# A change to a kernel

A Trainium2 kernel in Tile. Each change is traced through the code before it is run; then its result is given, and at the end why.

## The inputs

From the reference program:

~~~python
D_MODEL = 1024
BATCH = 1
SEQ = 512
DEPTH = 2
DEC_BATCH = 8
DEC_SEQ = 8
PAST_LEN = 256
PAGE_SIZE = 128
RET_HEADS = 4
RET_DK = 128
RET_DV = 128
RET_CHUNK = 128
RET_THETA = 10000.0
ATT_HEADS = 8
ATT_KV_HEADS = 2
ATT_HEAD_DIM = 64
ATT_GROUP = ATT_HEADS // ATT_KV_HEADS
ROPE_THETA = 500000.0
ROPE_DIM = ATT_HEAD_DIM // 4
IDX_HEADS = 4
IDX_DIM = 64
IDX_ROPE_DIM = IDX_DIM // 4
TOPK_MAX = 256
Q_BLOCK = 128
PLE_DIM = 256
NORM_EPS = 1e-6
GN_EPS = 1e-5
SPLIT_SIZES = (RET_HEADS * RET_DK, RET_HEADS * RET_DK, RET_HEADS * RET_DV, RET_HEADS * RET_DV,
               ATT_HEADS * ATT_HEAD_DIM, ATT_KV_HEADS * ATT_HEAD_DIM, ATT_KV_HEADS * ATT_HEAD_DIM,
               ATT_HEADS * ATT_HEAD_DIM, IDX_HEADS * IDX_DIM, IDX_DIM, IDX_HEADS, D_MODEL, D_MODEL)
IN_WIDTH = sum(SPLIT_SIZES)
kernel_name = "hybrid_retention_dsa_decode_step"
_drawn_inputs = setup_inputs
def setup_inputs(seed: int = 0) -> dict:
    key = jax.random.key(seed)
    ks = jax.random.split(key, 20)
    n_pages = PAST_LEN // PAGE_SIZE
    n_used = DEC_BATCH * n_pages
    n_pool = n_used + n_used // 4
    f32 = jnp.float32
    nrm = lambda k, s, sc: jax.random.normal(k, s, f32) * sc
    x_prompt = nrm(ks[0], (BATCH, SEQ, D_MODEL), 1.0)
    x_sample = nrm(ks[1], (DEC_BATCH, DEC_SEQ, D_MODEL), 1.0)
    cache_k = nrm(ks[2], (DEPTH, n_pool, PAGE_SIZE, ATT_KV_HEADS, ATT_HEAD_DIM), 1.0)
    cache_v = nrm(ks[3], (DEPTH, n_pool, PAGE_SIZE, ATT_KV_HEADS, ATT_HEAD_DIM), 1.0)
    cache_idx_k = nrm(ks[4], (DEPTH, n_pool, PAGE_SIZE, IDX_DIM), 1.0)
    state_ret = nrm(ks[5], (DEPTH, DEC_BATCH, RET_HEADS, RET_DK, RET_DV), 0.5)
    perm = jax.random.permutation(ks[6], n_pool)[:n_used]
    page_table = perm.reshape(DEC_BATCH, n_pages).astype(jnp.int32)
    p_prompt = nrm(ks[7], (DEPTH, BATCH, SEQ, PLE_DIM), 1.0)
    p_sample = nrm(ks[8], (DEPTH, DEC_BATCH, DEC_SEQ, PLE_DIM), 1.0)
    norm_gain = 1.0 + nrm(ks[9], (DEPTH, D_MODEL), 0.1)
    w_in = nrm(ks[10], (DEPTH, D_MODEL, IN_WIDTH), D_MODEL ** -0.5)
    q_norm_gain = 1.0 + nrm(ks[11], (DEPTH, ATT_HEAD_DIM), 0.1)
    k_norm_gain = 1.0 + nrm(ks[12], (DEPTH, ATT_HEAD_DIM), 0.1)
    w_o_ret = nrm(ks[13], (DEPTH, RET_HEADS * RET_DV, D_MODEL), (RET_HEADS * RET_DV) ** -0.5)
    w_o_att = nrm(ks[14], (DEPTH, ATT_HEADS * ATT_HEAD_DIM, D_MODEL), (ATT_HEADS * ATT_HEAD_DIM) ** -0.5)
    w_out = nrm(ks[15], (DEPTH, D_MODEL, D_MODEL), D_MODEL ** -0.5)
    w_ple_gate = nrm(ks[16], (DEPTH, D_MODEL, D_MODEL), D_MODEL ** -0.5)
    w_ple_proj = nrm(ks[17], (DEPTH, PLE_DIM, D_MODEL), PLE_DIM ** -0.5)
    return {"x_prompt": x_prompt, "x_sample": x_sample, "cache_k": cache_k, "cache_v": cache_v,
            "cache_idx_k": cache_idx_k, "state_ret": state_ret, "page_table": page_table,
            "p_prompt": p_prompt, "p_sample": p_sample, "norm_gain": norm_gain, "w_in": w_in,
            "q_norm_gain": q_norm_gain, "k_norm_gain": k_norm_gain, "w_o_ret": w_o_ret,
            "w_o_att": w_o_att, "w_out": w_out, "w_ple_gate": w_ple_gate, "w_ple_proj": w_ple_proj}
def setup_inputs(seed=0):
    import zlib
    import numpy as np
    out = dict(_drawn_inputs(seed))
    spreads = {}
    factors = {'q_norm_gain': 6.437}
    for name, (base, spread) in spreads.items():
        noise = np.random.default_rng([zlib.crc32(name.encode()), seed]).standard_normal(out[name].shape)
        drawn = base * np.exp(spread * noise) if base else spread * noise
        out[name] = __import__('jax').numpy.asarray(drawn.astype(out[name].dtype))
    for name, factor in factors.items():
        out[name] = (out[name] * factor).astype(out[name].dtype)
    return out
~~~

## The kernel

This version passes the check below. Parts that the changes do not touch are left out, as marked.

~~~python
import math
from contextlib import ExitStack
import numpy as np
import concourse.bass as bass
import concourse.tile as tile
from concourse import mybir
from concourse.bass import ds
from concourse._compat import with_exitstack
FT = mybir.dt.float32
FR = mybir.dt.float32r
BF = mybir.dt.bfloat16
I32 = mybir.dt.int32
AF = mybir.ActivationFunctionType
OP = mybir.AluOpType
AX = mybir.AxisListType
PSUM = bass.MemoryType.PSUM
D = 1024
KT = D // 128
NP = 512
NS = 64
T = NP + NS
TH = T // 2
TX = T + NS
DEPTH = 2
N_POOL = 20
BIG = float(2.0 ** 100)
REPL = -float(2.0 ** 126)
RET_EPS = 1e-5
EPS = 1e-6
TOPK_P = 128
TOPK_S = 66
LS = 320
CONSTS = {}
def _const_layout():
    off = 0
    for name, w in (("ident", 128), ("tri", 128), ("arope", 5 * 32), ("cb", 256),
                    ("dv", 16), ("dq", 16), ("dvs", 4), ("dqs", 4), ("mkg", 32), ("blk", NS), ("cbs", NS),
                    ("es", 256), ("es2", 2 * NS), ("hsel", 4)):
        CONSTS[name] = (off, w)
        off += w
    return off
NCONST = _const_layout()
def _const_array():
    f = np.float32
    a = np.zeros((128, NCONST), f)
    def put(name, v, rows=128):
        o, w = CONSTS[name]
        a[:rows, o:o + w] = np.asarray(v, f).reshape(rows, w)
# ... lines 49 to 51 left out
    pos = np.concatenate([np.arange(NP), np.tile(256 + np.arange(8), 8)]).astype(f)
# ... lines 53 to 85 left out
TRACE = None
class Op:
    __slots__ = ("eng", "fn", "a", "k", "outs", "ins", "dur", "dep", "idx")
    def __init__(self, eng, fn, name, a, k):
        self.eng, self.fn, self.a, self.k = eng, fn, a, k
        aps = [x for x in list(a) + list(k.values()) if isinstance(x, bass.AP)]
        out = k.get("out", a[0] if a else None)
        acc = k.get("accum_out")
        self.outs = [_box(x) for x in (out, acc) if x is not None]
        self.ins = [_box(x) for x in aps if x is not out and x is not acc]
        self.dur = _duration(eng, name, out, aps, a, k)
def _val(x):
    return x() if callable(x) else x
def _box(ap):
    span = 1 + sum(s * (n - 1) for s, n in list(ap.ap)[1:])
    t = ap.tensor
    if ap.space in (bass.MemoryType.SB, PSUM):
        row = list(ap.ap)[0][0] or 1
        p0 = _val(ap.start_partition)
        c0 = ap.offset % row if row > 1 else 0
        return t.name, p0, p0 + _val(ap.partition_size), c0, c0 + span
    first = list(ap.ap)[0]
    return t.name, 0, 1, ap.offset, ap.offset + span + first[0] * (first[1] - 1)
def _free(ap):
    n = 1
    for s, c in list(ap.ap)[1:]:
        n *= c
    return n
def _duration(eng, name, out, aps, a, k):
    n = max(_free(x) for x in aps)
    psum = any(x.space == PSUM for x in aps[1:])
    if eng == "PE":
        if name == "transpose":
            return 0.110
        lhs = aps[1]
        if lhs.dtype == FT:
            if _free(lhs) <= 32:
                return 0.030 + n * 0.4e-3
            return 4 * max(n, 64) / 2.4e3 * (0.55 if _free(lhs) <= 64 else 1.0)
        return max(n, 64) / 2.4e3 + 0.003
    if eng == "DVE":
        if name == "memset":
            return (n + 8) / 0.96e3
        ptr = sum(1 for x in aps[1:] if _free(x) == 1 and n > 4 and x.space != PSUM)
        if name in ("tensor_scalar", "tensor_copy") and not psum and all(x.dtype == FT for x in aps[:2]):
            return (n / 2 + 66) / 0.96e3 + 0.062 * min(ptr, 2)
        return (n + 64) / 0.96e3 + 0.062 * min(ptr, 2)
    if eng == "ACT":
        ptr = sum(1 for x in aps[1:] if _free(x) == 1 and n > 1)
        return (n + (61 if psum else 112)) / 1.2e3 + 0.093 * min(ptr, 2)
    if eng == "POOL":
        return 0.3 + 0.165 * n
    return 0.06
class Slots:
    def __init__(self, items):
        self.free = list(items)
        self.queue = []
class Get:
    def __init__(self, slots):
        self.slots = slots
class Event:
    def __init__(self, n=1):
        self.n = n
        self.queue = []
class Engine:
    def __init__(self, eng, obj):
        self._eng, self._obj = eng, obj
    def __getattr__(self, name):
        fn = getattr(self._obj, name)
        return lambda *a, **k: Op(self._eng, fn, name, a, k)
class Streams:
    HOP = {("DVE", "DVE"): 0.13, ("ACT", "ACT"): 0.13, ("POOL", "POOL"): 0.1, ("PE", "PE"): 0.0, ("SP", "SP"): 0.0,
           ("ACT", "PE"): 0.23, ("DVE", "PE"): 0.21, ("PE", "DVE"): 0.2, ("PE", "ACT"): 0.2, ("POOL", "DVE"): 0.07,
           ("POOL", "ACT"): 0.07, ("DVE", "POOL"): 0.2}
    def __init__(self):
        self.clock = dict.fromkeys(("PE", "DVE", "ACT", "POOL", "SP"), 0.0)
        self.dma = 0.0
        self.log = {}
        self.heads = []
        self.run = []
        self.count = 0
    def spawn(self, gen, prio):
        self.count += 1
        self.run.append(([gen, prio, self.count, None, 0.0], None))
    def put(self, slots, item):
        if slots.queue:
            self.run.append((slots.queue.pop(0), item))
        else:
            slots.free.append(item)
    def set(self, ev):
        ev.n -= 1
        if ev.n == 0:
            for st in ev.queue:
                self.run.append((st, None))
            ev.queue = []
    def _advance(self, st, value):
        gen = st[0]
        while True:
            try:
                x = gen.send(value)
            except StopIteration:
                return
            value = None
            if isinstance(x, Op):
                st[3] = x
                st[4] = self._ready(x)
                self.heads.append(st)
                return
            if isinstance(x, Get):
                if x.slots.free:
                    value = x.slots.free.pop(0)
                    continue
                x.slots.queue.append(st)
                return
            if x.n > 0:
                x.queue.append(st)
                return
    def _ready(self, op):
        t = 0.0
        op.dep = None
        for boxes, w in ((op.ins, False), (op.outs, True)):
            for name, p0, p1, c0, c1 in boxes:
                for e in self.log.get(name, ()):
                    if (w or e[6]) and e[0] < p1 and p0 < e[1] and e[2] < c1 and c0 < e[3]:
                        r = e[4] + self.HOP.get((e[5], op.eng), 0.15)
                        if r > t:
                            t, op.dep = r, e[7]
        return t
    def _note(self, op, end):
        low = min(self.clock["PE"], self.clock["DVE"], self.clock["ACT"]) - 5.0
        for boxes, w in ((op.ins, False), (op.outs, True)):
            for name, p0, p1, c0, c1 in boxes:
                es = self.log.get(name, [])
                if len(es) > 8:
                    es = [e for e in es if e[4] > low]
                if w:
                    es = [e for e in es if not (e[0] >= p0 and e[1] <= p1 and e[2] >= c0 and e[3] <= c1
                                                and e[5] == op.eng)]
                es.append((p0, p1, c0, c1, end, op.eng, w, op.idx))
                self.log[name] = es
    def go(self):
        clock = self.clock
        while True:
            while self.run:
                st, value = self.run.pop(0)
                self._advance(st, value)
            if not self.heads:
                return
            best = None
            for i, st in enumerate(self.heads):
                key = (max(clock[st[3].eng], st[4]), st[1], st[2])
                if best is None or key < best[0]:
                    best = (key, i)
            st = self.heads.pop(best[1])
            op = st[3]
            start = best[0][0]
            ins = op.fn(*op.a, **op.k)
            end = start + op.dur
            if TRACE is not None:
                TRACE.append((ins, op.eng, start, end, op.dep))
            op.idx = len(TRACE) - 1 if TRACE is not None else 0
            clock[op.eng] = end
            if op.eng == "SP":
                size = _val((op.a[0] if op.a else op.k["out"]).nbytes)
                self.dma = max(self.dma, start) + size / 0.3e6
                end = self.dma + 2.0
            self._note(op, end)
            self._advance(st, None)
@with_exitstack
def tile_hybrid_decoder(ctx: ExitStack, tc: tile.TileContext, A, O):
    nc = tc.nc
    ctx.enter_context(tc.manual_schedule())
    K = Streams()
    V, S, PE, SP, G = (Engine(n, o) for n, o in (("DVE", nc.vector), ("ACT", nc.scalar), ("PE", nc.tensor),
                                                 ("SP", nc.sync), ("POOL", nc.gpsimd)))
    lg = [math.log1p(-(2.0 ** (-5 - h))) for h in range(4)]
    cp = ctx.enter_context(tc.tile_pool(name="cp", bufs=1))
    xp = ctx.enter_context(tc.tile_pool(name="xp", bufs=2))
    dp = ctx.enter_context(tc.tile_pool(name="dp", bufs=1, space=bass.MemoryType.DRAM))
    pb = ctx.enter_context(tc.tile_pool(name="pb", bufs=1, space=PSUM))
    def slots(pool, name, shape, dtype, n):
        return Slots([pool.tile(shape, dtype, name=f"{name}{i}") for i in range(n)])
    BANK = {n: slots(pb, n, [128, 512], FT, c) for n, c in BANKS.items()}
    home = {id(b): s for s in BANK.values() for b in s.free}
    def free(ps):
        K.put(home[id(ps)], ps)
    cst = cp.tile([128, NCONST], FT, name="cst")
    def con(name, rows=128):
        o, w = CONSTS[name]
        return cst[:rows, o:o + w]
    def bc(ap, shape):
        return ap.to_broadcast(shape)
    def r3(ap, a):
        return ap.rearrange("p (a b) -> p a b", a=a)
    def flat(ap):
        return ap.rearrange("p a b -> p (a b)")
    ident = con("ident")
    esb = cp.tile([128, 256], BF, name="esb")
    ones = cp.tile([128, 1], FT, name="ones")
    mh = cp.tile([128, 8], FT, name="mh")
    pt = cp.tile([1, 16], I32, name="pt")
    gn = cp.tile([128, DEPTH, KT], FT, name="gn")
    gqk = cp.tile([128, DEPTH, 2, 64], FT, name="gqk")
    R = cp.tile([128, T], FT, name="R")
    rcol = cp.tile([128, 8], FT, name="rcol")
    rot = cp.tile([128, 2 * T], FT, name="rot")
    cosr, sinr = rot[:, 0:T], rot[:, T:2 * T]
    ssq = rot[:, 0:TX]
    xd = dp.tile([128, KT, T], FT, name="xd")
    WST = slots(cp, "wst", [128, 1024], FT, 2)
    WHI = slots(cp, "whi", [128, 1024], FR, 3)
    WLO = slots(cp, "wlo", [128, 1024], FR, 3)
    misc = cp.tile([128, 4 * T], FT, name="misc")
    RSM = slots(cp, "rsm", [128, 8], FT, 3)
    pages = []
    def setup():
        yield SP.dma_start(gn, A["norm_gain"])
        yield V.memset(ones, 1.0)
        yield V.memset(mh, -0.5)
    def setup2():
        yield SP.dma_start(cst, A["consts"])
        yield SP.dma_start(pt, A["page_table"])
        yield SP.dma_start(gqk.rearrange("p a b c -> p (a b c)"),
                           bass.AP(tensor=A["qk_gain"].tensor, offset=A["qk_gain"].offset,
                                   ap=[[0, 128], [1, DEPTH * 128]]))
        yield V.tensor_copy(esb, con("es"))
        for i in range(16):
            pages.append(nc.sync.value_load(pt[0:1, i:i + 1], min_val=0, max_val=N_POOL - 1))
        K.set(ready)
    ready = Event()
    W = {}
    class Unit:
        def __init__(self, srcs):
            self.srcs, self.parts, self.ev = srcs, [], Event(len(srcs))
            self.evs = [Event() for _ in srcs]
    def plan(l):
        def b(key, n, per):
            src = A[key[0]][l] if len(key) == 1 else A[key[0]][l, key[1]]
            return [(src[:, k * n:min(KT, k + per) * n], (min(KT, k + per) - k) * n) for k in range(0, KT, per)]
        def a(i):
            return [(A["wa"][l, i], 1024)]
        for st in PLAN:
            name, i = st[0], st[1:]
            if name == "kx":
                srcs = b(("wk",), 320, 3)
            elif name == "iq":
                srcs = b(("wq",), 260, 3)
            elif name in ("rv", "aq"):
                srcs = b(("wb", i[0] + (0 if name == "rv" else 2)), 256, 4)
            elif name in A_UNITS:
                srcs = a(A_UNITS[name] + i[0])
            elif name == "wo":
                srcs = [(A["wo"][l, i[0], i[1]], 1024)]
            elif name == "pp":
                srcs = [(A["wpp"][l, i[0]], 1024)]
            else:
                continue
            u = Unit(srcs)
            W[(l,) + st] = u
            yield u
    stage_ev = {}
    def load_weights(units):
        for n, (u, src, size) in enumerate(units):
            t = yield Get(WST)
            yield SP.dma_start(t[:, :size], src)
            K.spawn(convert(u, t, size, stage_ev[n], stage_ev[n + 1]), 1)
    def convert(u, t, size, prev, done):
        yield prev
        hi = yield Get(WHI)
        lo = yield Get(WLO)
        yield S.activation(hi[:, :size], t[:, :size], AF.Copy)
        yield V.tensor_tensor(lo[:, :size], t[:, :size], hi[:, :size].bitcast(FT), OP.subtract)
        K.put(WST, t)
        K.set(u.evs[len(u.parts)])
        u.parts.append((hi, lo))
        K.set(u.ev)
        K.set(done)
    def drop(u):
        for hi, lo in u.parts:
            K.put(WHI, hi)
            K.put(WLO, lo)
    def proj_a(u, off, mv, nk, evac, prio=0):
        yield u.ev
        hi, lo = u.parts[0]
        mhi, mlo = mv
        n = 3 * nk
        for a in range(2):
            cs = slice(a * TH, (a + 1) * TH)
            ps = yield Get(BANK["pm"])
            i = 0
            for k in range(nk):
                c = off + k * 128
                for ww, m in ((hi, mhi), (hi, mlo), (lo, mhi)):
                    yield PE.matmul(ps[:, :TH], ww[:, c:c + 128], m[:, k, cs], start=i == 0, stop=i == n - 1)
                    i += 1
            K.spawn(evac(ps, cs), prio)
    def proj_b(u, n, per, xh, xl, tiles, evac):
        yield u.ev
        for j in tiles:
            ps = yield Get(BANK["pm"])
            for k in range(KT):
                o = (k % per) * n
                hi, lo = (w[:, o:o + n] for w in u.parts[k // per])
                if j < 4:
                    c = slice(j * 128, (j + 1) * 128)
                    terms = ((xh[:, k, c], hi), (xl[:, k, c], hi), (xh[:, k, c], lo))
                else:
                    terms = ((xh[:, k, NP:TX], hi), (xh[:, k, NP:TX], lo))
                for i, (x, w) in enumerate(terms):
                    yield PE.matmul(ps[:, :n], x, w, start=k == 0 and i == 0,
                                    stop=k == KT - 1 and i == len(terms) - 1)
            K.spawn(evac(j, ps), 0)
        drop(u)
    def proj_kx(u, xh, xl, evs):
        banks = []
        for name in ("oT", "acc", "tq", "pm", "pm"):
            banks.append((yield Get(BANK[name])))
        for i in range(0, KT, 3):
            yield u.evs[i // 3]
            for k in range(i, min(KT, i + 3)):
                yield evs[k]
                for j, ps in enumerate(banks):
                    hi, lo = (w[:, (k - i) * 320:(k - i + 1) * 320] for w in u.parts[i // 3])
                    if j < 4:
                        c = slice(j * 128, (j + 1) * 128)
                        terms = ((xh[:, k, c], hi), (xl[:, k, c], hi), (xh[:, k, c], lo))
                    else:
                        terms = ((xh[:, k, NP:TX], hi), (xh[:, k, NP:TX], lo))
                    for n, (x, w) in enumerate(terms):
                        yield PE.matmul(ps[:, :320], x, w, start=k == 0 and n == 0,
                                        stop=k == KT - 1 and n == len(terms) - 1)
        drop(u)
        return banks
    def split(hi, lo, x):
        yield S.activation(hi, x, AF.Copy)
        yield V.tensor_tensor(lo, x, hi.bitcast(FT), OP.subtract)
    def then(gen, ev):
        yield from gen
        K.set(ev)
    def rsqrt(dst, src, scale, eps):
        n, w = src.shape
        m = yield Get(RSM)
        yield V.tensor_scalar(m[:n, :w], src, scale, eps, op0=OP.mult, op1=OP.add)
        yield G.tensor_tensor(dst, m[:n, :w], mh[:n, :w], OP.pow)
        K.put(RSM, m)
    def put_x(x, k, l, xh, xl, zs, first):
        yield S.activation(xh[:, k, :T], x, AF.Copy, scale=gn[:, l, k:k + 1])
        yield V.scalar_tensor_tensor(xl[:, k, :], x, gn[:, l, k:k + 1], xh[:, k, :T].bitcast(FT),
                                     op0=OP.mult, op1=OP.subtract)
        yield S.activation(xh[:, k, T:TX], xl[:, k, NP:T].bitcast(FT), AF.Copy)
        if k == 0:
            yield S.activation(ssq[:, :T], x, AF.Square)
            K.set(first)
        else:
            yield first
            sq = yield Get(zs)
            yield S.activation(sq, x, AF.Square)
            yield V.tensor_tensor(ssq[:, :T], ssq[:, :T], sq, OP.add)
            K.put(zs, sq)
    def zslots(n0, n1):
        return Slots([misc[:, i * T:(i + 1) * T] for i in range(n0, n1)])
    def layer(l, xh, xl, kxb):
        mv = (xh, xl)
        sides = []
        def side(gen, prio, *events):
            ev = Event()
            def wrap():
                yield from gen
                for e in events:
                    K.set(e)
                K.set(ev)
            sides.append(ev)
            K.spawn(wrap(), prio)
        e_r, e_rr = Event(), Event()
        e_q = {(j, u): Event() for j in range(5) for u in range(2)}
# ... lines 461 to 467 left out
        sg = tc.tile_pool(name="sg", bufs=1, reuse_waits="tile")
        sgp = sg.__enter__()
        silz = [sgp.tile([128, 4, T], FT, name=f"silz{i}") for i in range(2)]
        atc = tc.tile_pool(name="at", bufs=1, reuse_waits="tile")
        at = atc.__enter__()
        raw = [xp.tile([128, KT * TX], FT, name="xh"), xp.tile([128, KT * T], FT, name="xl")]
# ... lines 474 to 478 left out
        kdh = at.tile([128, 3, NP], FR, name="kdh")
        kdl = at.tile([128, 3, NP], FR, name="kdl")
        kts = r3(raw[1][:, ro + 2048:ro + 2176], 2)
        qss = at.tile([128, 8, 4, 8], FT, name="qss")
        sc4 = at.tile([NS, LS], FT, name="sc4")
        sb4 = at.tile([128, LS], BF, name="sb4")
# ... lines 485 to 487 left out
        ZT = Slots([(raw[0][:NS, 4448:4768], raw[0][:NS, 4768:5088])])
        KD = Slots([misc[:, 0:512]])
        QQ = Slots([misc[:, 512 + i * 256:768 + i * 256] for i in range(3)])
        SQ = Slots([misc[:, 1280 + i * 256:1536 + i * 256] for i in range(2)])
        KK = Slots([misc[:, 1792 + i * 192:1984 + i * 192] for i in range(2)])
        RP = Slots([r3(x, 2) for x in (misc[:, 2176:2304], at.tile([128, 128], FT, name="rp"))])
        SM = slots(at, "sm", [128, 16], FT, 6)
        IQS = slots(at, "iqs", [128, 4, 128], FR, 2)
        QS = slots(at, "qs", [128, 4, 128], FR, 5)
        T2 = slots(at, "t2k", [128, 512], FT, 5)
        S4 = slots(at, "s4", [128, 8, 128], FT, 2)
        KV = slots(at, "kv", [128, 8, 256], FT, 1)
        TB = slots(at, "tb", [128, TH], FT, 2)
        SO = slots(at, "so", [128, 128], FT, 2)
        GS = slots(at, "gs", [128, 36], FT, 2)
        def stats():
            yield V.memset(ssq[:, T:], 1.0)
            ps = yield Get(BANK["tr"])
            for j in range(5):
                yield PE.matmul(ps[:, j:j + 1], ssq[:, j * 128:(j + 1) * 128], ones, start=True, stop=True)
            yield from rsqrt(rcol[:, :5], ps[:, :5], 1.0 / D, EPS)
            K.put(BANK["tr"], ps)
            K.set(e_r)
            yield ready
            ps = yield Get(BANK["tr"])
            for j in range(4):
                yield PE.transpose(ps[:, j * 128:(j + 1) * 128], bc(rcol[:, j:j + 1], [128, 128]), ident)
            yield S.activation(R[:, :NP], ps, AF.Copy)
            K.put(BANK["tr"], ps)
            ps = yield Get(BANK["tr"])
            yield PE.transpose(ps[:, :128], bc(rcol[:, 4:5], [128, 128]), ident)
            yield S.activation(R[:, NP:], ps[:, :NS], AF.Copy)
            K.put(BANK["tr"], ps)
            yield SP.dma_start(rot, A["rot"])
# ... lines 522 to 524 left out
        def pull(j, ps, n):
            if j < 4:
                return ps[:, :n], 128, None
            z = yield Get(ZT)
            yield S.activation(z[0][:, :n], ps[NS:, :n], AF.Copy)
            yield V.tensor_tensor(z[1][:, :n], ps[:NS, :n], z[0][:, :n], OP.add)
            free(ps)
            return z[1][:, :n], NS, z
        def pulled(j, ps, z):
            if j < 4:
                free(ps)
            else:
                K.put(ZT, z)
        def rope(x, j, n, H):
            rp = yield Get(RP)
            ra = r3(rp[:, 0], 4)
            rb = r3(rp[:, 1], 4)
            t = r3(con("arope", n), 5)[:, j]
            yield V.tensor_tensor(ra[:n, :H], x[:, :, 0:16], bc(t[:, None, 0:16], [n, H, 16]), OP.mult)
            yield V.tensor_tensor(rb[:n, :H, 0:8], x[:, :, 8:16], bc(t[:, None, 16:24], [n, H, 8]), OP.mult)
            yield V.tensor_tensor(rb[:n, :H, 8:16], x[:, :, 0:8], bc(t[:, None, 24:32], [n, H, 8]), OP.mult)
            yield V.tensor_tensor(x[:, :, 0:16], ra[:n, :H], rb[:n, :H], OP.add)
            K.put(RP, rp)
        def headnorm(x, sq, n, H):
            sm = yield Get(SM)
            ss, rs = sm[:n, 0:H], sm[:n, 8:8 + H]
            yield V.tensor_reduce(ss, sq, AX.X, OP.add)
            yield from rsqrt(rs, ss, 1.0 / 64, EPS)
            yield V.tensor_tensor(x, x, bc(rs[:, :, None], [n, H, 64]), OP.mult)
            K.put(SM, sm)
        def kx(j, ps):
            yield ready
            yield e_r
            src, n, z = yield from pull(j, ps, 320)
            r = rcol[:n, j:j + 1]
            kkt = yield Get(KK)
            kk = r3(kkt[:n], 3)
            yield S.activation(kkt[:n], src[:, 0:192], AF.Copy, scale=r)
            yield S.activation(av[:n, j], src[:, 192:320], AF.Copy, scale=r)
            pulled(j, ps, z)
            kv = kk[:, 1:3]
# ... lines 566 to 575 left out
            if j < 4:
# ... lines 577 to 581 left out
                yield from split(kdh[:, :, rows], kdl[:, :, rows], r3(b[:, :384], 3))
            else:
                yield V.memset(kdt[:NS, 64:128], 0.0)
                yield V.tensor_copy(kdt[:NS, 0:64], kk[:, 0])
                yield PE.transpose(b[:, 0:NS], kdt[:NS, 0:128], ident[:NS, :NS])
                yield PE.transpose(b[:, NS:2 * NS], flat(kv), ident[:NS, :NS])
                K.put(KD, kdt)
                yield S.activation(flat(kts), b[:, :2 * NS], AF.Copy)
            K.put(BANK["ta"], b)
            K.set(e_kt[j])
# ... lines 592 to 596 left out
        def cross_split(dst, ps):
            d = dst.rearrange("p (a b) t -> p a b t", b=2)
            yield S.activation(d[0:64, :, 0, :], ps[0:64], AF.Copy)
            yield V.tensor_tensor(d[64:128, :, 0, :], ps[0:64], d[0:64, :, 0, :].bitcast(FT), OP.subtract)
            yield S.activation(d[64:128, :, 1, :], ps[64:128], AF.Copy)
            yield V.tensor_tensor(d[0:64, :, 1, :], ps[64:128], d[64:128, :, 1, :].bitcast(FT), OP.subtract)
        iqt = {}
        def iqx(j, ps):
            yield e_r
            src, n, z = yield from pull(j, ps, 260)
            r = rcol[:n, j:j + 1]
            qt = yield Get(QQ)
            iq = r3(qt[:n], 4)
            yield S.activation(qt[:n], src[:, 0:256], AF.Copy, scale=r)
            yield V.tensor_scalar(iwt[:n, j], src[:, 256:260], r, 1.0 / 16, op0=OP.mult, op1=OP.mult)
            pulled(j, ps, z)
            yield from rope(iq, j, n, 4)
            if j < 4:
# ... lines 615 to 620 left out
                yield from cross_split(q, r3(b[:, :256], 2))
            else:
                kdt = yield Get(KD)
                b = yield Get(BANK["ta"])
# ... lines 625 to 634 left out
        def topk(x, n, k):
            for i in range(0, k, 8):
                m = yield Get(SM)
                m8 = m[:n, 0:8]
                yield V.max(m8, x)
                if k - i < 8:
                    yield V.memset(m8[:, k - i:8], REPL)
                yield V.match_replace(x, m8, x, REPL)
                K.put(SM, m)
        def indexer(j):
# ... lines 645 to 647 left out
            L = (j + 1) * 128
            s = scs[j]
            for h in range(4):
# ... lines 651 to 659 left out
                if h == 0:
                    yield V.tensor_scalar(s[:, :L - 128], rl[:, :L - 128], w, None, op0=OP.mult)
                    yield V.scalar_tensor_tensor(s[:, L - 128:], rl[:, L - 128:], w, con("cb")[:, 0:128],
                                                 op0=OP.mult, op1=OP.add)
                else:
                    yield V.scalar_tensor_tensor(s, rl, w, s, op0=OP.mult, op1=OP.add)
                K.put(T2, t)
# ... lines 667 to 669 left out
        def indexer_s():
# ... lines 671 to 689 left out
            for g in range(2):
# ... lines 691 to 701 left out
                rl = t[:, :LS]
                yield V.tensor_scalar(rl, ps, 0.0, wsel[:, g:g + 1], op0=OP.max, op1=OP.mult)
                K.put(BANK["tq"], b)
                yield PE.matmul(psc, con("es2")[:, g * NS:(g + 1) * NS], rl, start=g == 0, stop=g == 1)
                K.put(T2, t)
            K.put(S4, kt)
            yield S.activation(sc4[:, :256], psc[:, :256], AF.Copy)
            yield V.tensor_tensor(sc4[:, 256:], psc[:, 256:], con("cbs", NS), OP.add)
            K.put(BANK["acc"], bs)
# ... lines 711 to 714 left out
        def aqx(u):
            def evac(j, ps):
                yield e_r
                src, n, z = yield from pull(j, ps, 256)
                r = rcol[:n, j:j + 1]
                qt = yield Get(QQ)
                q = r3(qt[:n], 4)
# ... lines 722 to 729 left out
                if j < 4:
# ... lines 731 to 735 left out
                    yield from cross_split(qst[j, u], r3(b[:, :256], 2))
                else:
                    b = yield Get(BANK["ta"])
                    for i in range(2):
# ... lines 740 to 747 left out
        def softmax(ps, bias, P, bank):
            sm = yield Get(SM)
            mx, s = sm[:, 0:1], sm[:, 8:9]
            if bias is None:
                yield V.tensor_reduce(mx, ps, AX.X, OP.max)
                yield V.tensor_scalar(mx, mx, -0.125, None, op0=OP.mult)
                yield S.activation(P, ps, AF.Exp, bias=mx, scale=0.125, accum_out=s)
                K.put(BANK["tq"], bank)
            else:
                yield V.tensor_tensor_reduce(out=P, in0=ps, in1=bias, scale=-0.125, scalar=3.0e38, op0=OP.add,
                                             op1=OP.min, accum_out=mx)
                K.put(BANK["tq"], bank)
                yield S.activation(P, P, AF.Exp, bias=mx, scale=-1.0, accum_out=s)
            yield V.reciprocal(s, s)
            yield S.activation(P, P, AF.Copy, scale=s)
            K.put(SM, sm)
        def head(j, u, g, kv, oT, done):
            L = max(256, (j + 1) * 128)
            bias = con("cb") if j == 0 else scs[j]
            q = qst[j, u][:, (g % 2) * 2 + kv]
            P = yield Get(T2)
# ... lines 769 to 773 left out
            PT = yield Get(T2)
            pT = yield Get(BANK["ta"])
            W_ = (j + 1) * 128
            for k in range(j + 1):
                yield PE.transpose(pT[:, k * 128:(k + 1) * 128], P[:, k * 128:(k + 1) * 128], ident)
            K.put(T2, P)
            yield S.activation(PT[:, :W_], pT[:, :W_], AF.Copy)
            K.put(BANK["ta"], pT)
            for k in range(j + 1):
# ... lines 783 to 787 left out
        HD = Slots([None] * HEADS_IN_FLIGHT)
        def attend():
            yield e_k
            for j in range(4):
# ... lines 792 to 795 left out
                for u in range(2):
                    yield e_q[j, u]
                    for g in (2 * u, 2 * u + 1):
                        for kv in range(2):
                            yield Get(HD)
                            K.spawn(head(j, u, g, kv, oT, done), 3)
                yield done
                for u in range(2):
# ... lines 804 to 808 left out
        def attend_s():
# ... lines 810 to 812 left out
            for g in range(2):
# ... lines 814 to 820 left out
                for kv in range(2):
                    hb = slice(kv * 64, kv * 64 + 64)
                    P = yield Get(T2)
# ... lines 824 to 834 left out
                    PT = yield Get(T2)
# ... lines 836 to 839 left out
                    K.put(T2, P)
                    yield S.activation(PT[:, :256], pT[:, :256], AF.Copy)
                    yield S.activation(PT[:NS, 256:384], pT[:NS, 256:384], AF.Copy)
                    K.put(BANK["ta"], pT)
                    o = oS[:, kv * 64:(kv + 1) * 64]
# ... lines 845 to 853 left out
                so = yield Get(SO)
                yield S.activation(so, oS[:, :128], AF.Copy)
                K.put(BANK["oT"], oS)
                pT = yield Get(BANK["ta"])
# ... lines 858 to 863 left out
        def rvx(u):
            def evac(j, ps):
                yield e_r
                src, n, z = yield from pull(j, ps, 256)
                r = rcol[:n, j:j + 1]
                d = r3(con("dv"), 4)[:, j] if j < 4 else con("dvs", NS)
                yield V.scalar_tensor_tensor(r3(vr[:n, j, u * 256:(u + 1) * 256], 2), r3(src, 2), r,
                                             bc(d[:, u * 2:u * 2 + 2, None], [n, 2, 128]), op0=OP.mult, op1=OP.mult)
                pulled(j, ps, z)
                K.set(e_v)
            return evac
        def views(h):
            t = {}
            o = (h % 2) * (2 * T + 32)
            for name, w in (("qT", T + 32), ("kT", T)):
                t[name] = raw[1][:, o:o + w]
                o += w
            o = 2560
            for name, w in (("kn", 640), ("S", 384), ("ins", 96), ("os", 256), ("inn", 512)):
                t[name] = raw[0][:, o:o + w]
                o += w
            return t
# ... lines 886 to 900 left out
        def silu(dst, ev):
            def evac(ps, cs):
                yield e_rr
                d = dst[:, cs]
                yield V.tensor_tensor(d, ps[:, :TH], R[:, cs], OP.mult)
                K.put(BANK["pm"], ps)
                th = yield Get(TB)
                yield S.activation(th, d, AF.Tanh, scale=0.5)
                yield V.scalar_tensor_tensor(d, th, 1.0, d, op0=OP.add, op1=OP.mult)
                K.put(TB, th)
                K.set(ev)
            return evac
        def group_norm(o, n):
            gs = yield Get(GS)
            st, mvt, rs = r3(gs[:, 0:24], 4), r3(gs[:, 24:32], 4), gs[:, 32:36]
            for c in range(n):
                yield V.bn_stats(st[:, c], o[:, c])
            for c in range(n):
                yield V.bn_aggr(mvt[:, c], st[:, c])
            yield from rsqrt(rs[:, :n], mvt[:, :n, 1], 1.0, RET_EPS)
            for c in range(n):
                yield V.tensor_scalar(o[:, c], o[:, c], mvt[:, c, 0:1], rs[:, c:c + 1],
                                      op0=OP.subtract, op1=OP.mult)
            K.put(GS, gs)
        e_kns = {h: Event() for h in range(4)}
        PRV = Slots([None])
        SRV = Slots([None])
        def ret_p(h, t):
# ... lines 929 to 940 left out
            for c in range(4):
                cc = slice(c * 128, (c + 1) * 128)
                yield PE.transpose(pk[:, cc], kT[:, cc], ident)
            yield S.activation(kn[:, :512], pk, AF.Copy)
            K.put(BANK["tr"], pk)
            pS = yield Get(BANK["acc"])
            for c in range(4):
                cc = slice(c * 128, (c + 1) * 128)
                yield PE.matmul(pS[:, :128], kn[:, cc], vr[:, c, hc], start=c == 0, stop=True, skip_group_check=True)
                if c < 3:
                    yield S.activation(t["S"][:, cc], pS[:, :128], AF.Copy)
            so = yield Get(SO)
            yield S.activation(so, pS[:, :128], AF.Copy, scale=math.exp(NP * lg[h]))
            K.put(BANK["acc"], pS)
            po = yield Get(BANK["acc"])
# ... lines 956 to 974 left out
        def ret_s(h, t):
# ... lines 976 to 988 left out
            yield V.tensor_tensor(ins[:NS, :NS], b[:NS, :NS], con("blk", NS), OP.mult)
            yield S.activation(kns, b[:NS, 128:256], AF.Copy)
            K.put(BANK["tr"], b)
            vs = vr[:NS, 4, hc]
# ... lines 993 to 1033 left out
        U = lambda *st: W[(l,) + st]
        zt = {}
        la = None
        for st in PLAN:
            name, i = st[0], st[1:]
            if name == "kx":
                for j in range(5):
                    K.spawn(kx(j, kxb[j]), 0)
            elif name == "iq":
                yield from proj_b(U("iq"), 260, 3, xh, xl, (1, 4, 2, 3), iqx)
# ... lines 1044 to 1047 left out
            elif name == "az":
                yield from proj_a(U(*st), 0, mv, KT, silu(silz[1][:, i[0]], e_az))
                drop(U(*st))
            elif name in ("rq", "rk", "rz"):
                h = i[0]
                t = views(h)
                if name == "rz":
                    ev = silu(silz[0][:, h], e_h[h])
                else:
                    ev = ropeT(t["qT" if name == "rq" else "kT"], e_h[h], e_hd[h - 2] if h > 1 else None)
                yield from proj_a(U(*st), 0, mv, KT, ev)
                drop(U(*st))
                if name == "rz":
                    side(ret_p(h, t), 4)
                    side(ret_s(h, t), 5)
            elif name in ("gr", "ga"):
                if name == "gr" and i[0] == 0:
                    for e in list(e_q.values()) + list(e_iq.values()) + [e_k, e_rr]:
                        yield e
                    ZS = zslots(0, 4)
                z = yield Get(ZS)
                zt[st] = z
                def gate(z):
                    def evac(ps, cs):
                        yield V.tensor_tensor(z[:, cs], ps[:, :TH], R[:, cs], OP.mult)
                        K.put(BANK["pm"], ps)
                        yield S.activation(z[:, cs], z[:, cs], AF.Tanh, scale=0.5)
                    return evac
                yield from proj_a(U(*st), 0, mv, KT, gate(z))
                drop(U(*st))
            elif name == "wo":
                continue
            elif name == "merge":
                d = i[0]
                if la is None:
# ... lines 1083 to 1085 left out
                    yh = xp.tile([128, KT, TX], FR, name="xh")
                    yl = xp.tile([128, KT, T], FR, name="xl")
                    lac = tc.tile_pool(name="la", bufs=1, reuse_waits="tile")
                    la = lac.__enter__()
                    oh = [la.tile([128, 4, T], FR, name=f"oh{x}") for x in range(2)]
                    ol = [la.tile([128, 4, T], FR, name=f"ol{x}") for x in range(2)]
                    e_o = [Event(4), Event(4)]
                    for x in range(2):
                        for c in range(4):
                            K.spawn(then(split(oh[x][:, c], ol[x][:, c], silz[x][:, c]), e_o[x]), 0)
                    e_m = Event(KT)
                th = [zt["gr", d], zt["ga", d]]
                def mul(z, ev):
                    def evac(ps, cs):
                        yield V.scalar_tensor_tensor(z[:, cs], z[:, cs], 1.0, ps[:, :TH], op0=OP.add, op1=OP.mult)
                        K.put(BANK["pm"], ps)
                        K.set(ev)
                    return evac
                def fin(d, th, ev):
                    yield ev
                    yield V.tensor_tensor(th[0], th[0], th[1], OP.add)
                    K.put(ZS, th[1])
                    yield from split(yh[:, d, :T], yl[:, d], th[0])
                    K.put(ZS, th[0])
                    K.set(e_m)
                ev = Event(4)
                for x in range(2):
# ... lines 1113 to 1115 left out
                    if d % 2:
                        drop(u)
                K.spawn(fin(d, th, ev), 0)
        yield e_m
        lac.__exit__(None, None, None)
        sg.__exit__(None, None, None)
        y = (yh, yl)
        lbc = tc.tile_pool(name="lb", bufs=1, reuse_waits="tile")
        lb = lbc.__enter__()
        xa = lb.tile([128, KT, T], FT, name="xa")
        pp = lb.tile([128, KT, T], FT, name="pp")
        ph = lb.tile([128, 2, T], FR, name="ph")
        pl = lb.tile([128, 2, T], FR, name="pl")
        pst = lb.tile([128, 2, T], FT, name="pst")
        def load_p():
            yield SP.dma_start(pst, A["pT"][l])
            yield from split(ph, pl, pst)
        e_p = Event()
        K.spawn(then(load_p(), e_p), 2)
        zh = xp.tile([128, KT, TX], FR, name="xh")
        zl = xp.tile([128, KT, T], FR, name="xl")
# ... lines 1137 to 1140 left out
        def load_x():
            for d in range(KT):
                x = yield Get(ZS)
                yield SP.dma_start(x, A["xT"][:, d, :] if l == 0 else xd[:, d, :])
                xs[d] = x
                K.set(e_x[d])
        K.spawn(load_x(), 2)
        def resid(d, ev):
            def evac(ps, cs):
                yield e_x[d]
                yield V.scalar_tensor_tensor(xa[:, d, cs], ps[:, :TH], 0.25, xs[d][:, cs], op0=OP.mult, op1=OP.add)
                K.put(BANK["pm"], ps)
                K.set(ev)
            return evac
        def resid2(d, ev):
            yield ev
            K.put(ZS, xs[d])
            yield from split(zh[:, d, :T], zl[:, d], xa[:, d])
            K.set(e_z)
        def keep(d):
            def evac(ps, cs):
                yield S.activation(pp[:, d, cs], ps[:, :TH], AF.Copy)
                K.put(BANK["pm"], ps)
                K.set(e_pp[d])
            return evac
        for d in range(KT):
            ev = Event(2)
            K.spawn(resid2(d, ev), 0)
            yield from proj_a(U("wout", d), 0, y, KT, resid(d, ev))
            drop(U("wout", d))
        yield e_p
        for d in range(KT):
            yield from proj_a(U("pp", d // 4), (d % 4) * 256, (ph, pl), 2, keep(d))
            if d % 4 == 3:
                drop(U("pp", d // 4))
        yield e_z
        last = l + 1 == DEPTH
        if not last:
            nh = xp.tile([128, KT, TX], FR, name="xh")
            nl = xp.tile([128, KT, T], FR, name="xl")
        else:
            nh = nl = None
        e_e = Event(KT)
        e_n = [Event() for _ in range(KT)]
        e_sq = Event()
        def ple(th, ev):
            def evac(ps, cs):
                yield S.activation(th[:, cs], ps[:, :TH], AF.Tanh, scale=0.5)
                K.put(BANK["pm"], ps)
                K.set(ev)
            return evac
        def ple2(d, th, ev):
            yield ev
            yield e_pp[d]
            yield V.scalar_tensor_tensor(th, th, 1.0, pp[:, d], op0=OP.add, op1=OP.mult)
            yield V.scalar_tensor_tensor(xa[:, d], th, 0.5, xa[:, d], op0=OP.mult, op1=OP.add)
            K.put(ZS, th)
            if last:
                yield SP.dma_start(O["y"][:, d, :], xa[:, d])
            else:
                yield from put_x(xa[:, d], d, l + 1, nh, nl, ZS, e_sq)
                K.set(e_n[d])
                yield SP.dma_start(xd[:, d, :], xa[:, d])
            K.set(e_e)
        for d in range(KT):
            th = yield Get(ZS)
            ev = Event(2)
            K.spawn(ple2(d, th, ev), 0)
            yield from proj_a(U("wpg", d), 0, (zh, zl), KT, ple(th, ev))
            drop(U("wpg", d))
        if not last:
            kxb = yield from proj_kx(W[l + 1, "kx"], nh, nl, e_n)
        yield e_e
        lbc.__exit__(None, None, None)
        return nh, nl, kxb
    def main():
        xh = xp.tile([128, KT, TX], FR, name="xh")
        xl = xp.tile([128, KT, T], FR, name="xl")
        yield from setup()
        units = [(u, s, n) for l in range(DEPTH) for u in plan(l) for s, n in u.srcs]
        for n in range(len(units) + 1):
            stage_ev[n] = Event(0 if n == 0 else 1)
        K.spawn(load_weights(units), 1)
        zs = zslots(0, 4)
        evs = [Event() for _ in range(KT)]
        e_sq = Event()
        def load(k):
            x = yield Get(zs)
            yield SP.dma_start(x, A["xT"][:, k, :])
            yield from put_x(x, k, 0, xh, xl, zs2, e_sq)
            K.put(zs, x)
            K.set(evs[k])
        zs2 = zslots(3, 4)
        zs.free.pop()
        for k in range(KT):
            K.spawn(load(k), 0)
        K.spawn(setup2(), 2)
        kxb = yield from proj_kx(W[0, "kx"], xh, xl, evs)
        for l in range(DEPTH):
            xh, xl, kxb = yield from layer(l, xh, xl, kxb)
    K.spawn(main(), 9)
    K.go()
BANKS = {"pm": 3, "tq": 1, "ta": 1, "oT": 1, "tr": 1, "acc": 1}
HEADS_IN_FLIGHT = 3
A_UNITS = {"az": 0, "rq": 4, "rk": 8, "rz": 12, "gr": 16, "ga": 24, "wout": 32, "wpg": 40}
PLAN = [("kx",), ("iq",), ("rv", 0), ("rv", 1)] + [("az", g) for g in range(4)] + [("aq", 0), ("aq", 1)]
PLAN += [(n, h) for h in range(4) for n in ("rq", "rk", "rz")]
PLAN += [("gr", 0), ("ga", 0), ("gr", 1), ("ga", 1)]
for _d in range(KT):
    PLAN += [("wo", x, _d // 2) for x in range(2) if _d % 2 == 0] + [("merge", _d)]
    PLAN += [("gr", _d + 2), ("ga", _d + 2)] if _d + 2 < KT else []
PLAN += [("wout", d) for d in range(KT)] + [("pp", 0), ("pp", 1)] + [("wpg", d) for d in range(KT)]
def _prepare(x_prompt, x_sample, cache_k, cache_v, cache_idx_k, state_ret, page_table, p_prompt, p_sample,
             norm_gain, w_in, q_norm_gain, k_norm_gain, w_o_ret, w_o_att, w_out, w_ple_gate, w_ple_proj):
    c = np.ascontiguousarray
    def chan(a):
        a = np.asarray(a)
        return a.reshape(a.shape[:-1] + (a.shape[-1] // 128, 128))
    def tok(ap, as_):
        return np.concatenate([np.asarray(ap).reshape(NP, -1), np.asarray(as_).reshape(NS, -1)], 0)
    d = {}
    d["consts"], d["rot"] = _const_array()
    d["page_table"] = c(np.asarray(page_table).reshape(1, 16))
    d["norm_gain"] = c(chan(norm_gain).transpose(2, 0, 1))
    d["qk_gain"] = c(np.stack([np.asarray(q_norm_gain), np.asarray(k_norm_gain)], 1).reshape(-1))
    d["xT"] = c(chan(tok(x_prompt, x_sample)).transpose(2, 1, 0))
    d["pT"] = c(np.stack([chan(tok(p_prompt[i], p_sample[i])).transpose(2, 1, 0) for i in range(DEPTH)]))
    w_in = np.asarray(w_in)
    offs = np.cumsum([0, 512, 512, 512, 512, 512, 128, 128, 512, 256, 64, 4, 1024, 1024])
    rq, rk, rv, rz, aq, ak, av, az, iq, ik, iw, gr, ga = [w_in[:, :, offs[i]:offs[i + 1]] for i in range(13)]
    def heads(w):
        return w.reshape(DEPTH, D, 2, 4, 64).transpose(0, 1, 3, 2, 4).reshape(DEPTH, D, 512)
    def kmajor(w):
        n = w.shape[-1]
        return w.reshape(DEPTH, -1, 128, n).transpose(0, 2, 1, 3)
    def cols(w, n):
        k = kmajor(w)
        b = k.reshape(DEPTH, 128, k.shape[2], -1, n).transpose(0, 3, 1, 2, 4)
        return b
    aq, az = heads(aq), heads(az)
    d["wk"] = c(kmajor(np.concatenate([ik, ak, av], -1)).reshape(DEPTH, 128, -1))
    d["wq"] = c(kmajor(np.concatenate([iq, iw], -1)).reshape(DEPTH, 128, -1))
    d["wb"] = c(np.concatenate([cols(rv, 256), cols(aq, 256)], 1).reshape(DEPTH, 4, 128, -1))
# ... lines 1284 to 1300 left out
_OUTS = {"y": (128, KT, T), "k": (DEPTH, T, 128), "v": (DEPTH, T, 128), "ik": (DEPTH, T, 64),
         "rsp": (DEPTH, 4, 128, 128), "rss": (DEPTH, 4, 128, 1024)}
def kernel(**inputs):
# ... lines 1304 to 1307 left out
    A = {k[3:]: nc.dram_tensor(k, v.shape, mybir.dt.from_np(v.dtype), kind="ExternalInput").ap()
         for k, v in arrays.items()}
    O = {k: nc.dram_tensor(f"out_{k}", s, FT, kind="ExternalOutput").ap() for k, s in _OUTS.items()}
# ... lines 1311 to 1323 left out
~~~

## The check

Each version is built for the chip and then run in the instruction-level simulator with its race detector on. The run must end, and the outputs must be finite and agree with the reference within bounds. A version can fail by a data race, a semaphore race, a deadlock, NaN or inf, wrong values, a read of memory that it has not written, or a refusal by the build. The simulator fills memory that was never written with NaN and refuses most reads of bytes that still belong to an earlier tile. Tile gives a tile its slot at its first write; tiles of one tag take their slots in the order in which the code first writes them, while other ready work may be reordered; a deadlock over slots is found when the kernel is built. The race detector takes semaphore waits and drains, with what follows from them, as order. Queue order serves between TensorE's matmuls and transposes, except in the row-tile case below; on another engine it does not order a compute instruction's write after an earlier compute instruction's read, whatever the distance. It also counts as data races, when nothing orders them, two engines on one PSUM bank and 32-partition quadrant, reads included; two matmuls from different row tiles of one tiling mode into one bank and quadrant; and two Pool instructions in which different Q7 cores both read or both write the same 16 partitions, the cores being counted from each operand's start partition. A wait on an engine's compute instruction covers its earlier compute instructions. Most reads of SBUF or PSUM bytes last written under another tensor's name are refused, padding included.

## Change 1, to the kernel above

~~~diff
--- before.py
+++ after.py
@@ -135,7 +135,7 @@
         return (n + (61 if psum else 112)) / 1.2e3 + 0.093 * min(ptr, 2)
     if eng == "POOL":
         return 0.3 + 0.165 * n
-    return 0.06
+    return 0.45
 class Slots:
     def __init__(self, items):
         self.free = list(items)
@@ -247,8 +247,8 @@
             clock[op.eng] = end
             if op.eng == "SP":
                 size = _val((op.a[0] if op.a else op.k["out"]).nbytes)
-                self.dma = max(self.dma, start) + size / 0.3e6
-                end = self.dma + 2.0
+                self.dma = max(self.dma, start + 1.1) + size / 0.35e6
+                end = self.dma + 1.0
             self._note(op, end)
             self._advance(st, None)
 @with_exitstack
@@ -302,6 +302,7 @@
         yield SP.dma_start(gn, A["norm_gain"])
         yield V.memset(ones, 1.0)
         yield V.memset(mh, -0.5)
+        yield S.activation(rcol[:, 0:1], ones, AF.Copy)
     def setup2():
         yield SP.dma_start(cst, A["consts"])
         yield SP.dma_start(pt, A["page_table"])
@@ -313,6 +314,7 @@
             pages.append(nc.sync.value_load(pt[0:1, i:i + 1], min_val=0, max_val=N_POOL - 1))
         K.set(ready)
     ready = Event()
+    second = Event()
     W = {}
     class Unit:
         def __init__(self, srcs):
@@ -327,7 +329,7 @@
         for st in PLAN:
             name, i = st[0], st[1:]
             if name == "kx":
-                srcs = b(("wk",), 320, 3)
+                srcs = b(("wk",), 320, 2)
             elif name == "iq":
                 srcs = b(("wq",), 260, 3)
             elif name in ("rv", "aq"):
@@ -346,6 +348,8 @@
     stage_ev = {}
     def load_weights(units):
         for n, (u, src, size) in enumerate(units):
+            if n == 1:
+                yield second
             t = yield Get(WST)
             yield SP.dma_start(t[:, :size], src)
             K.spawn(convert(u, t, size, stage_ev[n], stage_ev[n + 1]), 1)
@@ -400,12 +404,12 @@
         banks = []
         for name in ("oT", "acc", "tq", "pm", "pm"):
             banks.append((yield Get(BANK[name])))
-        for i in range(0, KT, 3):
-            yield u.evs[i // 3]
-            for k in range(i, min(KT, i + 3)):
+        for i in range(0, KT, 2):
+            yield u.evs[i // 2]
+            for k in range(i, i + 2):
                 yield evs[k]
                 for j, ps in enumerate(banks):
-                    hi, lo = (w[:, (k - i) * 320:(k - i + 1) * 320] for w in u.parts[i // 3])
+                    hi, lo = (w[:, (k - i) * 320:(k - i + 1) * 320] for w in u.parts[i // 2])
                     if j < 4:
                         c = slice(j * 128, (j + 1) * 128)
                         terms = ((xh[:, k, c], hi), (xl[:, k, c], hi), (xh[:, k, c], lo))
@@ -1227,14 +1231,16 @@
         def load(k):
             x = yield Get(zs)
             yield SP.dma_start(x, A["xT"][:, k, :])
+            if k == 2:
+                K.set(second)
             yield from put_x(x, k, 0, xh, xl, zs2, e_sq)
             K.put(zs, x)
             K.set(evs[k])
         zs2 = zslots(3, 4)
         zs.free.pop()
         for k in range(KT):
-            K.spawn(load(k), 0)
-        K.spawn(setup2(), 2)
+            K.spawn(load(k), 2 if k else 0)
+        K.spawn(setup2(), 3)
         kxb = yield from proj_kx(W[0, "kx"], xh, xl, evs)
         for l in range(DEPTH):
             xh, xl, kxb = yield from layer(l, xh, xl, kxb)
~~~

### Trace

1. The hunks, in diff order.
   - `_duration`: the SP fallback changes from 0.06 to 0.45. This is the trace-time cost model only.
   - `go`: the DMA estimate changes in start, rate and tail. It alters the issue order only.
   - `setup`: adds a ScalarE copy of `ones` into `rcol[:, 0:1]`.
   - New `second = Event()`, count 1.
   - `plan`: `kx` changes from 3 to 2 k-tiles per part, so the part width changes from 960 to 640.
   - `load_weights`: waits on `second` before unit 1.
   - `proj_kx`: strides by 2, indexing `u.evs[i // 2]` and `u.parts[i // 2]`.
   - `load`: sets `second` at k == 2. Priorities change to 0 for k = 0 and 2 for the rest, and `setup2` becomes 3.

2. Cost model. `op.dur` and `end` feed `clock`, `log` and the key `(max(clock, ready), prio, count)`. None of these emits a semaphore. They only reorder the issue of the generators' heads. Each generator keeps its own order, and `Get` and `Event` keep their own discipline. Does a later estimated end remove an order? `_ready` only picks a candidate, so the synchronisation does not come from it. Closed by `ins = op.fn(*op.a, **op.k)`, which is called whatever the estimate.

3. New activation. `yield V.memset(ones, 1.0)` precedes `yield S.activation(rcol[:, 0:1], ones, AF.Copy)` in the same generator, so `ones` is written under its own name before it is read. Shapes are [128, 1] and [128, 1], fp32, both in SBUF, and ScalarE may read and write SBUF. The ScalarE neighbours are the later `put_x` and `convert` activations, which do not touch `rcol`. The next writer of `rcol` is `rsqrt(rcol[:, :5], ...)` on Pool inside `stats`, a tracked write after write on one tile. Column 0 is overwritten there before `K.set(e_r)` lets any evacuation read it. Harmless.

4. Event `second`. Who sets it, and can the setter be starved? `zs = zslots(0, 4)` followed by `zs.free.pop()` leaves three items. The generators `load(0)`, `load(1)` and `load(2)` are spawned in that order, so `Get(zs)` gives them slots 0, 1 and 2 at once. Each then stands at its `SP.dma_start`. The SP ops need nothing from the weights, so load(2)'s DMA is issued, and afterwards `K.set(second)` brings n to 0. `load_weights` issues unit 0 first, then waits at `yield second`. If the set came earlier, `_advance` finds `x.n > 0` false and loops on. It is set once and waited on once. No cycle here.

5. The loads themselves. load(0) runs `put_x` with k == 0, squares into `ssq[:, :T]` and sets `first`. load(1) and the later ones wait on `first`, then take the single slot in `zs2` (`misc[:, 3T:4T]`), which is disjoint from slots 0 to 2. Each returns its `zs` item, so loads 3 to 7 follow. A middle trip, k = 4, takes whichever slot was returned. All eight `evs` get set without needing any weight part.

6. Indexing in `proj_kx`. i = 0, 2, 4, 6. At i = 0, k = 0 and 1, with columns 0:320 and 320:640 of part 0. At i = 4, part 2. At i = 6, part 3 with k = 6 and 7. The source side, `range(0, KT, 2)`, gives four sources of 2·320 = 640 columns, which fit a [128, 1024] tile. `Unit` makes `evs` of length 4 and `Event(4)`. The indices agree, in both layers.

7. Slots that four parts need. `WHI = slots(cp, "whi", [128, 1024], FR, 3)`, and the same for `WLO`. The diff touches neither. Each part takes one whole `hi` and one whole `lo` in `convert`, and they return only in `drop(u)`. In `proj_kx`, `drop(u)` stands after the whole i loop. The old split of 3 gave parts of k 0–2, 3–5 and 6–7, which is three parts for three slots. The new split gives four. By hand for layer 0:
   - convert 0 takes whi0/wlo0, appends and sets `u.evs[0]` and `stage_ev[1]`.
   - convert 1 takes whi1/wlo1 and sets `u.evs[1]`.
   - convert 2 takes whi2/wlo2 and sets `u.evs[2]` and `stage_ev[3]`.
   - convert 3 passes `yield prev`, reaches `hi = yield Get(WHI)` with `free` empty, and is queued in `WHI.queue`.

   Can anything else return a WHI slot? Only `drop` calls `K.put(WHI, hi)`. No other unit has been converted yet, because the `stage_ev` chain keeps convert 4 behind convert 3. So `u.evs[3]` is never set.

8. What `proj_kx` does then. It issues the matmuls for k = 0 to 5 on the five banks and stands at `yield u.evs[3]`. `drop(u)` lies beyond that wait. The circle is: convert 3 needs a slot, the slot needs `drop`, `drop` needs k = 6 and 7, and those need convert 3. No reordering helps, since three slots cannot hold four parts.

9. How this circle shows itself. It lies among Python generators, not among issued instructions. `load_weights` has two `WST` tiles. convert 3 still holds one, unit 4 takes the other, and the following `Get(WST)` queues. The loads and `setup2` run to their ends. Then `run` and `heads` are both empty, and `go` executes `if not self.heads:` / `return`. There is no exception and no check for waiting generators. `tile_hybrid_decoder` ends normally after `K.go()`, and its pools close through the exit stack.

10. What was issued. The stream holds the weight loads and conversions, the x loads, the `put_x` work, the constants and three quarters of the kx accumulation. `layer` was never entered, so no generator that could store results exists. The store `yield SP.dma_start(O["y"][:, d, :], xa[:, d])` and any others inside `layer` are never issued. Every issued instruction waits only on earlier issued ones, so the chip program itself can end. The `ExternalOutput` tensors are never written, and unwritten memory holds NaN in the simulator.

11. Does another stop come before that? The accumulation groups in the five banks lack their `stop` matmuls. The Trainium skill's PSUM page says `last_mm` has no observable effect on hardware, so by that nothing hangs, and no one reads the banks. The tail of `kernel` is left out, so whether it tests for unfinished generators cannot be seen. Several tiles (`R`, `xd`, bank `tr`) are never written before their pools close, and the printed lines show no refusal for that.

12. Weighing. The `rcol` write, `second` and the cost model all close. The fault of step 7 is certain on every schedule: four held parts against three WHI/WLO slots. Since `go` returns silently, the forecast is a truncated kernel that ends, with outputs left as NaN. A reported deadlock is the next likeliest form, should the unseen tail or the builder notice.

Verdict before the run: it produces NaN or inf (chance of passing: 2 in 100).

### Result

The version produced NaN or inf.

~~~text
output 0 (1, 512, 1024): relative error nan (under 2e-2 is asked for); farthest at (0, 0, 0): nan for 1.366117238998413; 524288 of 524288 elements are not finite
output 1 (8, 8, 1024): relative error nan (under 2e-2 is asked for); farthest at (0, 0, 0): nan for -2.5223886966705322; 65536 of 65536 elements are not finite
output 2 (2, 1, 512, 2, 64): relative error nan (under 2e-2 is asked for); farthest at (0, 0, 0, 0, 0): nan for -1.0552797317504883; 131072 of 131072 elements are not finite
output 3 (2, 1, 512, 2, 64): relative error nan (under 2e-2 is asked for); farthest at (0, 0, 0, 0, 0): nan for -0.17637035250663757; 131072 of 131072 elements are not finite
output 4 (2, 1, 512, 64): relative error nan (under 2e-2 is asked for); farthest at (0, 0, 0, 0): nan for -1.8572648763656616; 65536 of 65536 elements are not finite
output 5 (2, 1, 4, 128, 128): relative error nan (under 2e-2 is asked for); farthest at (0, 0, 0, 0, 0): nan for 0.37335529923439026; 131072 of 131072 elements are not finite
output 6 (2, 8, 8, 2, 64): relative error nan (under 2e-2 is asked for); farthest at (0, 0, 0, 0, 0): nan for 0.03222031146287918; 16384 of 16384 elements are not finite
output 7 (2, 8, 8, 2, 64): relative error nan (under 2e-2 is asked for); farthest at (0, 0, 0, 0, 0): nan for -0.5684820413589478; 16384 of 16384 elements are not finite
output 8 (2, 8, 8, 64): relative error nan (under 2e-2 is asked for); farthest at (0, 0, 0, 0): nan for -1.2357474565505981; 8192 of 8192 elements are not finite
output 9 (2, 8, 4, 128, 128): relative error nan (under 2e-2 is asked for); farthest at (0, 0, 0, 0, 0): nan for 0.07265282422304153; 1048576 of 1048576 elements are not finite
~~~

## Trying a fix

Steps 7 to 9 found it. All ten outputs nan, from output 0's 524288 elements to output 9's 1048576, match `layer` never entered. `srcs = b(("wk",), 320, 2)` set it off. Three WHI/WLO slots must serve four parts, so `proj_kx` must release each part after its last matmul.

~~~diff
--- before.py
+++ after.py
@@ -419,5 +419,7 @@
                         yield PE.matmul(ps[:, :320], x, w, start=k == 0 and n == 0,
                                         stop=k == KT - 1 and n == len(terms) - 1)
-        drop(u)
+            hi, lo = u.parts[i // 2]
+            K.put(WHI, hi)
+            K.put(WLO, lo)
         return banks
     def split(hi, lo, x):
~~~

Part 0 returns its pair after the matmuls of k = 1 are issued, so convert 3 gets slots and sets `u.evs[3]`. Each pair returns once, keeping three in circulation without more SBUF. Tile must order the conversion's writes after the earlier TensorE reads, as it does after `drop`. The new risk is that `layer` now runs under the changed issue order and cost estimates, where a bank or slot circle could still hide; its printed acquisitions show none. Chance of passing: 87 in 100.

The patched version passed the check.

The pass confirms that returning the pairs inside the `i` loop ends the stall, with every hunk kept; no hunk was tested alone, and the patched version was not run on a chip. It cures the fault and adds no `yield` to the generators; the conversion of part 3 reuses the tiles of part 0, so its writes come after the matmuls that read them. "must release each part after its last matmul" is too strong: returning part 0's pair early would be enough. No other printed place needs mending: `iq`, with `drop` last, has three parts.

## Why change 1 failed

The deciding rule is in the code: parts held until one final `drop(u)` may not outnumber the tiles of `WHI` and `WLO`, and `go` returns silently when `run` and `heads` are empty. The passing kernel was protected by its split of 3, which gave three parts for three slots.

A chip would be harmed too (not run): the truncated program holds no output stores.

The trace in hindsight. The forecast was right, by the real cause. Steps 7 and 8 decided it, step 9 supplied the silent return of `go`, and step 10 the unwritten outputs.

Step 11 left open whether the unseen tail of `kernel` or a never-written tile stops the build. The result settles that: the version was built, ran to its end and was compared. The reported deadlock that step 12 ranked second did not occur. No second fault showed; the cost model, `second` and the `rcol` copy stand in the patched version, which passed.

To carry over. When a change cuts a unit into more parts that are all held until one final release, count the parts against the slots of the pool they come from. Check also what the issue loop does with generators still waiting: here `go` returns silently and leaves the outputs unwritten.
